# A change to a kernel

A Trainium2 kernel in Tile. Each change is traced through the code before it is run; then its result is given, and at the end why.

## The inputs

From the reference program:

~~~python
D_MODEL = 1024
BATCH = 1
SEQ = 512
DEPTH = 2
POOL_WIDTH = D_MODEL // 4
FOURIER_WIDTH = D_MODEL // 4
ATTN_WIDTH = D_MODEL // 2
POOL_WINDOWS = (2, 4, 8, 16)
N_POOL_GROUPS = len(POOL_WINDOWS)
POOL_GROUP_DIM = POOL_WIDTH // N_POOL_GROUPS
N_FOURIER_GROUPS = 4
FOURIER_GROUP_DIM = FOURIER_WIDTH // N_FOURIER_GROUPS
ATTN_HEADS = 4
ATTN_HEAD_DIM = ATTN_WIDTH // (2 * ATTN_HEADS)
ATTN_V_DIM = 2 * ATTN_HEAD_DIM
Q_BLOCK = 128
D_FF = 2816
IN_COLS = POOL_WIDTH + FOURIER_WIDTH + 3 * ATTN_WIDTH
NORM_EPS = 1e-6
HEAD_DIM = 64
N_HEADS_MOBA = 6
N_HEADS_DIL = 6
N_HEADS_MEM = 4
D_MOBA = N_HEADS_MOBA * HEAD_DIM
D_DIL = N_HEADS_DIL * HEAD_DIM
D_MEM = N_HEADS_MEM * HEAD_DIM
D_MIX = D_MOBA + D_DIL + D_MEM
D_IN = 4 * D_MOBA + 4 * D_DIL + 2 * D_MEM
N_MEM = 256
MOBA_BLOCK = 256
MOBA_TOPK = 3
MOBA_Q_CHUNK = 32
DIL_PATTERNS = ((128, 1), (512, 4), (2048, 16))
ROPE_THETA = 10000.0
EPS = 1e-6
_drawn_inputs = setup_inputs
def setup_inputs(seed=0):
    out = dict(first_inputs(seed))
    for name, value in second_inputs(seed + 1).items():
        if name != "x":
            out[name + "_2"] = value
    return out
def setup_inputs(seed=0):
    import zlib
    import numpy as np
    out = dict(_drawn_inputs(seed))
    spreads = {}
    factors = {'mem_2': 2.718, 'norm_g_2': 8.0, 'mem_norm_g_2': 8.0, 'qk_g_2': 8.0}
    for name, (base, spread) in spreads.items():
        noise = np.random.default_rng([zlib.crc32(name.encode()), seed]).standard_normal(out[name].shape)
        drawn = base * np.exp(spread * noise) if base else spread * noise
        out[name] = __import__('jax').numpy.asarray(drawn.astype(out[name].dtype))
    for name, factor in factors.items():
        out[name] = (out[name] * factor).astype(out[name].dtype)
    return out
~~~

## The kernel

This version passes the check below. Parts that the changes do not touch are left out, as marked.

~~~python
import itertools
import math
import numpy as np
import concourse.bass as _bass
import concourse.bacc as _bacc
import concourse.tile as _tile
from concourse import mybir as _mybir
from concourse.bass_utils import run_bass_kernel_spmd as _run
F = _mybir.dt.float32
R = _mybir.dt.float32r
ALU = _mybir.AluOpType
AF = _mybir.ActivationFunctionType
PSUM = _bass.MemoryType.PSUM
P = 128
T = 512
D = 1024
KT = 8
FF = 2816
FT = 22
NMEM = 256
EPS = 1e-6
BIG = 1e30
NTAP = 3e38
G_FFN1, G_MIX, G_FFN2 = 0, 16, 32
G_FINAL = 48
G_N2 = 56
G_MEM = 72
G_POOL = 88
G_HEAD = 92
G_QK = 100
G_COLS = 132
def lam_init_of(layer):
    return 0.8 - 0.6 * math.exp(-0.3 * layer)
class Kernel:
    def __init__(self, tc, a):
        self.tc, self.nc, self.a = tc, tc.nc, a
    def mm3(self, out, sh, sl, mh, ml, start, stop, skip=False):
        mm = self.nc.tensor.matmul
        kw = dict(skip_group_check=True) if skip else {}
        mm(out, sh, mh, start=start, stop=False, **kw)
        mm(out, sh, ml, start=False, stop=False, **kw)
        mm(out, sl, mh, start=False, stop=stop, **kw)
    def hi(self, out, src, scale=None):
        if scale is None:
            self.nc.scalar.copy(out, src)
        else:
            self.nc.scalar.activation(out, src, AF.Copy, scale=scale)
    def lo(self, eng, out, src, hi):
        eng.tensor_tensor(out, src, hi.bitcast(F), op=ALU.subtract)
    def stream(self, chunks):
        self.parts = [(c, lo, min(512, n - lo)) for c, (_, n) in enumerate(chunks) for lo in range(0, n, 512)]
        self.chunks = chunks
        self.ready = []
        self.pos = 0
    def prep(self):
# ... lines 56 to 60 left out
        if lo == 0:
            src, cols = self.chunks[c]
            self.wf = self.wp.tile([P, 1024], F, tag="wf", name="wf", bufs=2)
            nc.sync.dma_start(self.wf[:, :cols], src)
        wf = self.wf[:, lo:lo + n]
        wh = self.wp.tile([P, 512], R, tag="wh", name="wh", bufs=3)
        wl = self.wp.tile([P, 512], R, tag="wl", name="wl", bufs=3)
# ... lines 68 to 70 left out
    def weights(self):
        while len(self.ready) < 3 and self.pos < len(self.parts):
            self.prep()
        return self.ready.pop(0)
    def split_x(self, k, gcol):
        nc = self.nc
        g = self.gc[:, gcol + k:gcol + k + 1]
        xh = self.xp.tile([P, T], R, tag=f"xh{k}", name="xh")
        xl = self.xp.tile([P, T], R, tag=f"xl{k}", name="xl")
        self.hi(xh, self.x[k], scale=g)
        nc.vector.scalar_tensor_tensor(xl, self.x[k], g, xh.bitcast(F), op0=ALU.mult, op1=ALU.subtract)
        self.xh[k], self.xl[k] = xh, xl
    def add_square(self, src, n=T):
        nc = self.nc
        if self.nsq == 0:
            self.ss = self.sp.tile([P, T], F, tag="ss", name="ss", bufs=1)
            nc.scalar.activation(self.ss[:, :n], src, AF.Square)
        else:
            sq = self.sp.tile([P, T], F, tag="sq", name="sq", bufs=1)
            nc.scalar.activation(sq[:, :n], src, AF.Square)
            eng = nc.vector if self.nsq == KT - 1 else nc.gpsimd
            eng.tensor_tensor(self.ss[:, :n], self.ss[:, :n], sq[:, :n], op=ALU.add)
        self.nsq += 1
    def token_mean(self, src, rhs, nt, ncol):
        pm = self.ps.tile([P, 16], F, tag="tp", name="pm", bufs=2)
        for i in range(nt):
            self.nc.tensor.matmul(pm[:, i * ncol:(i + 1) * ncol], src[:, i * P:(i + 1) * P], rhs,
                                  start=True, stop=True)
        return pm
    def rsqrt(self, out, z):
        n = z.shape[-1]
        self.nc.gpsimd.tensor_tensor(out, z, self.mhalf[:, :n], op=ALU.pow)
    def spread(self, cols):
        pt = self.ps.tile([P, T], F, tag="tp", name="spread", bufs=2)
        for i, c in enumerate(cols):
            self.nc.tensor.transpose(pt[:, i * P:(i + 1) * P], c.to_broadcast([P, P]), self.ident)
        return pt
    def norm_stats(self, eps_z=None, want_R=True):
        nc = self.nc
        pm = self.token_mean(self.ss, self.oneD, 4, 1)
        self.nsq = 0
        z4 = self.sp.tile([P, 4], F, tag="z4", name="z4", bufs=2)
        if eps_z is None:
            nc.vector.tensor_scalar(z4, pm[:, :4], EPS, None, op0=ALU.add)
        else:
            nc.vector.scalar_tensor_tensor(z4, eps_z, EPS, pm[:, :4], op0=ALU.mult, op1=ALU.add)
        r4 = self.sp.tile([P, 4], F, tag="r4", name="r4", bufs=2)
        self.rsqrt(r4, z4)
        Rb = None
        if want_R:
            pt = self.spread([r4[:, i:i + 1] for i in range(4)])
            Rb = self.sp.tile([P, T], F, tag="R", name="R", bufs=2)
            nc.vector.tensor_copy(Rb, pt)
        return z4, r4, Rb
    def acc(self, shape=(P, T)):
        return self.ps.tile(list(shape), F, tag="acc", name="acc", bufs=3)
    def proj(self, rh=None, rl=None, n=KT, out=None):
        rh, rl = (self.xh, self.xl) if rh is None else (rh, rl)
        out = self.acc() if out is None else out
        for k in range(n):
            if k % 4 == 0:
                wh, wl = self.weights()
            c = slice(k % 4 * P, (k % 4 + 1) * P)
            self.mm3(out, wh[:, c], wl[:, c], rh[k], rl[k], k == 0, k == n - 1)
        return out
    def ffn(self, gnext, after):
        nc = self.nc
        _, _, Rb = self.norm_stats()
        hh, hl = [], []
        with self.tc.tile_pool(name="ffn", bufs=1) as fp:
            for f in range(FT):
                pg = self.proj()
                pu = self.ps.tile([P, T], F, tag="sc", name="up", bufs=2)
                self.proj(out=pu)
                g = fp.tile([P, T], F, tag="g", name="g", bufs=2)
                nc.vector.tensor_tensor(g, pg, Rb, op=ALU.mult)
                u = fp.tile([P, T], F, tag="u", name="u", bufs=2)
                nc.vector.tensor_tensor(u, pu, Rb, op=ALU.mult)
                nc.scalar.activation(g, g, AF.Silu)
                nc.gpsimd.tensor_tensor(u, u, g, op=ALU.mult)
                h = fp.tile([P, T], R, tag=f"hh{f}", name="hh")
                l = fp.tile([P, T], R, tag=f"hl{f}", name="hl")
                self.hi(h, u)
                self.lo(nc.gpsimd, l, u, h)
                hh.append(h)
                hl.append(l)
            for d in range(KT):
                po = self.proj(hh, hl, FT)
                nc.vector.scalar_tensor_tensor(self.x[d], po, 0.5, self.x[d], op0=ALU.mult, op1=ALU.add)
                after(d)
    def ffn_chunks(self, i):
        out = []
        for f in range(FT):
            out.append((self.a["wgu"][i, f, 0], 1024))
            out.append((self.a["wgu"][i, f, 1], 1024))
        for d in range(KT):
            for c0 in (0, 8, 16):
                n = (min(c0 + 8, FT) - c0) * P
                out.append((self.a["wdn"][i, d, :, c0 * P:c0 * P + n], n))
        return out
    def mix_chunks(self, l):
        a = self.a
        w = lambda *cs: [(a["wmi"][l, c], 1024) for c in cs]
        out = [(a["wmv"][l, c], 1024) for c in range(4)]
        out += w(4, 5, 6, 7, 2, 3, 8, 9)
        out += [(a["dft_c"], 256), (a["dft_t"][0], 1024), (a["dft_t"][1], 1024)]
        out += w(10, 11)
        out += [(a["dft_t"][2], 1024), (a["dft_t"][3], 1024), (a["fw"][l], 512)]
        out += w(0, 1) + [(a["poolw"][l], 256)]
        return out + [(a["wmo"][l, c], 1024) for c in range(KT)]
    def lam(self):
        nc = self.nc
        lv = self.sp.tile([P, 8], F, tag="lv", name="lv", bufs=1)
        nc.sync.dma_start(lv, self.a["lamv"])
        pr = self.sp.tile([P, 4], F, tag="pr", name="pr", bufs=1)
        nc.vector.tensor_tensor(pr, lv[:, 0:4], lv[:, 4:8], op=ALU.mult)
        ones = self.sp.tile([P, P], F, tag="sq", name="ones", bufs=1)
        nc.vector.memset(ones, 1.0)
        pe = self.ps.tile([P, 16], F, tag="tp", name="pm", bufs=2)
        nc.tensor.matmul(pe[:, :4], ones, pr, start=True, stop=True)
        e = self.sp.tile([P, 4], F, tag="el", name="el", bufs=1)
        nc.scalar.activation(e, pe[:, :4], AF.Exp)
        self.nlam = self.cp.tile([P, 2], F, name="nlam")
        for l in range(2):
            nc.vector.scalar_tensor_tensor(self.nlam[:, l:l + 1], e[:, 2 * l + 1:2 * l + 2], -lam_init_of(l),
                                           e[:, 2 * l:2 * l + 1], op0=ALU.add, op1=ALU.subtract)
        self.ghead = self.cp.tile([P, 8], F, name="ghead")
        for l in range(2):
            nc.vector.tensor_scalar(self.ghead[:, 4 * l:4 * l + 4], self.gc[:, G_HEAD + 4 * l:G_HEAD + 4 * l + 4],
                                    1.0 - lam_init_of(l), None, op0=ALU.mult)
    @staticmethod
    def weave(main, fill):
        for _ in main:
            next(fill, None)
        for _ in fill:
            pass
    def mix(self, l, after):
        nc, a = self.nc, self.a
        z4, r4, Rb = self.norm_stats()
        with self.tc.tile_pool(name="mix", bufs=1) as mp:
            yh, yl = [None] * KT, [None] * KT
            def y_tile(k):
                yh[k] = mp.tile([P, T], R, tag=f"yh{k}", name="yh")
                yl[k] = mp.tile([P, T], R, tag=f"yl{k}", name="yl")
            vps = [self.acc() for _ in range(3)] + [self.ps.tile([P, T], F, tag="o", name="o", bufs=1)]
            for k in range(KT):
                wh, wl = self.weights()
                for tt in range(4):
                    t = slice(tt * P, (tt + 1) * P)
                    self.mm3(vps[tt], self.xh[k][:, t], self.xl[k][:, t], wh, wl, k == 0, k == KT - 1)
            vh, vl = [], []
            for tt in range(4):
                h = mp.tile([P, T], R, tag=f"vh{tt}", name="vh")
                lo = mp.tile([P, T], R, tag=f"vl{tt}", name="vl")
# ... lines 225 to 228 left out
            def pair(tag, src, eng=nc.vector):
                h = mp.tile([P, T], R, tag=tag + "h", name=tag + "h", bufs=2)
                lo = mp.tile([P, T], R, tag=tag + "l", name=tag + "l", bufs=2)
                self.hi(h, src)
                self.lo(eng, lo, src, h)
                return h, lo
            def pooling():
                mm = []
                for i in range(2):
                    pa = self.proj()
                    af = mp.tile([P, 544], F, tag="af", name="af", bufs=1)
# ... lines 240 to 242 left out
                    s = mp.tile([P, 544], F, tag="f0", name="s0", bufs=2)
                    s2 = mp.tile([P, 544], F, tag="f0", name="s1", bufs=2)
                    def add(o, p0, c0, c1, src, b0, b1):
                        nc.gpsimd.tensor_tensor(o[p0:P, c0:c1], src[p0:P, c0 + b0:c1 + b0], src[p0:P, c0 + b1:c1 + b1],
                                                op=ALU.add)
# ... lines 248 to 254 left out
                    ic = mp.tile([P, T], F, tag="f1", name="icnt", bufs=2)
# ... lines 256 to 272 left out
            def fourier():
                fs = []
                for i in range(2):
                    pf = self.proj()
                    ff = mp.tile([P, T], F, tag="f0", name="ff", bufs=2)
# ... lines 278 to 283 left out
                for i in range(2):
                    for th in range(2):
                        gh = mp.tile([P, 2, 256], R, tag="yh" + slots[2 * i + th], name="gh")
                        gl = mp.tile([P, 2, 256], R, tag="yl" + slots[2 * i + th], name="gl")
# ... lines 288 to 319 left out
            def operands(h):
                q_s, kh_s, kl_s = [], [], []
                for which in range(2):
                    pq = self.proj()
                    f = mp.tile([P, T], F, tag="f0", name="qk", bufs=2)
                    nc.vector.scalar_tensor_tensor(f, pq, -0.125 if which == 0 else 1.0, Rb, op0=ALU.mult, op1=ALU.mult)
                    hi, lo = pair("i", f)
                    for j in range(2):
                        src = slice(64 * j, 64 * j + 64)
                        if which == 0:
                            s = mp.tile([P, T], R, tag=f"q{j}", name="q", bufs=2)
                            nc.sync.dma_start(s.bitcast(F)[0:64, :], hi.bitcast(F)[src, :])
                            nc.sync.dma_start(s.bitcast(F)[64:P, :], lo.bitcast(F)[src, :])
                            q_s.append(s)
                        else:
                            for part, lst, tag in ((hi, kh_s, "kh"), (lo, kl_s, "kl")):
                                s = mp.tile([P, T], R, tag=f"{tag}{j}", name=tag, bufs=2)
                                nc.sync.dma_start(s.bitcast(F)[0:64, :], part.bitcast(F)[src, :])
                                nc.sync.dma_start(s.bitcast(F)[64:P, :], part.bitcast(F)[src, :])
                                lst.append(s)
                    if which == 1:
                        ops[h] = (q_s, kh_s, kl_s)
                    yield
            def attend(h):
                q_s, kh_s, kl_s = ops[h]
                al = mp.tile([P, 896], F, tag="al", name="al", bufs=1)
                nc.sync.dma_start(al, a["alibi"][h])
                l0 = self.sp.tile([P, 4], F, tag="l0", name="l0", bufs=2)
                po = self.ps.tile([P, T], F, tag="o", name="o", bufs=1)
                hs = slice(h * P, (h + 1) * P)
                for half in range(2):
                    AH = mp.tile([P, 4, 256], R, tag="AH", name="AH", bufs=2)
                    AL = mp.tile([P, 4, 256], R, tag="AL", name="AL", bufs=2)
                    for ii in range(2):
                        i = 2 * half + ii
                        t = slice(i * P, (i + 1) * P)
                        ps_, ls = [], []
                        for j in range(2):
                            sc = self.ps.tile([P, T], F, tag="sc", name="sc", bufs=2)
                            nc.tensor.matmul(sc, q_s[j][:, t], kh_s[j], start=True, stop=False)
                            nc.tensor.matmul(sc, q_s[j][:, t], kl_s[j], start=False, stop=True)
                            p = mp.tile([P, T], F, tag=f"p{j}", name="p", bufs=2)
                            m = self.sp.tile([P, 1], F, tag="m", name="m", bufs=4)
                            nc.vector.tensor_tensor_reduce(p, sc, al[:, 384 - P * i:896 - P * i], 1.0, NTAP,
                                                           op0=ALU.add, op1=ALU.min, accum_out=m)
                            lt = l0[:, i:i + 1] if j == 0 else self.sp.tile([P, 1], F, tag="l1", name="l1", bufs=2)
                            nc.scalar.activation(p, p, AF.Exp, bias=m, scale=-1.0, accum_out=lt)
                            ps_.append(p)
                            ls.append(lt)
                        c = self.sp.tile([P, 1], F, tag="c", name="c", bufs=2)
                        nc.vector.reciprocal(c, ls[1])
                        nc.vector.scalar_tensor_tensor(c, ls[0], c, self.nlam[:, l:l + 1], op0=ALU.mult, op1=ALU.mult)
                        nc.vector.scalar_tensor_tensor(ps_[0], ps_[1], c, ps_[0], op0=ALU.mult, op1=ALU.add)
                        pt = self.ps.tile([P, 4, P], F, tag="tp", name="pt", bufs=2)
                        for kt in range(4):
                            nc.tensor.transpose(pt[:, kt], ps_[0][:, kt * P:(kt + 1) * P], self.ident)
                        o = slice(ii * P, (ii + 1) * P)
                        self.hi(AH[:, :, o], pt)
                        self.lo(nc.vector, AL[:, :, o], pt, AH[:, :, o])
                        if ii == 0:
                            yield
                    for kt in range(4):
                        self.mm3(po[:, half * 256:half * 256 + 256], vh[kt][:, hs], vl[kt][:, hs], AH[:, kt], AL[:, kt],
                                 half == 0 and kt == 0, half == 1 and kt == 3, skip=True)
                    if half == 0:
                        yield
                of = mp.tile([P, T], F, tag="f1", name="of", bufs=2)
                self.hi(of, po)
                sq = mp.tile([P, T], F, tag="p0", name="osq", bufs=2)
                nc.gpsimd.tensor_tensor(sq, of, of, op=ALU.mult)
                pm = self.token_mean(sq, self.oneV, 4, 1)
                w = self.sp.tile([P, 4], F, tag="hw", name="hw", bufs=2)
                nc.vector.tensor_tensor(w, l0, l0, op=ALU.mult)
                nc.vector.scalar_tensor_tensor(w, w, EPS, pm[:, :4], op0=ALU.mult, op1=ALU.add)
                rn = self.sp.tile([P, 4], F, tag="rn", name="rn", bufs=2)
                self.rsqrt(rn, w)
                pt = self.spread([rn[:, i:i + 1] for i in range(4)])
                nc.vector.scalar_tensor_tensor(of, of, self.ghead[:, 4 * l + h:4 * l + h + 1], pt, op0=ALU.mult, op1=ALU.mult)
                y_tile(4 + h)
                self.hi(yh[4 + h], of)
                self.lo(nc.vector, yl[4 + h], of, yh[4 + h])
                yield
            for _ in operands(0):
                pass
            fo, po_ = fourier(), pooling()
            some = lambda g, n: (x for _, x in zip(range(n), g))
            chain = itertools.chain
            self.weave(attend(0), chain(operands(1), some(fo, 2)))
            self.weave(attend(1), chain(operands(2), some(fo, 2)))
            self.weave(attend(2), chain(operands(3), fo))
            self.weave(attend(3), po_)
            self.out_proj(yh, yl, after)
    def out_proj(self, yh, yl, after):
        for d in range(KT):
            po = self.proj(yh, yl)
            self.nc.vector.tensor_tensor(self.x[d], po, self.x[d], op=ALU.add)
            after(d)
    STACKS, GATES = 7, 5
    GROUPS = (0, 3, 1, 2)
    def hyb_chunks(self, l):
        a = self.a
        ops, gates = [], []
        for g in range(4):
            o = [(a["w2q"][l, 4 * g + i], 1024) for i in range(4 if g < 3 else 2)]
            o += [(a["wkv"][l, c], 1024) for c in range(4)] if g == 3 else [(a["w2v"][l, g, c], 1024) for c in range(2)]
            ops.append(o)
            gates.append([(a["w2g"][l, 2 * g + i], 1024) for i in range(2)])
        out = list(ops[self.GROUPS[0]])
        for i, g in enumerate(self.GROUPS):
            out += gates[g] + (ops[self.GROUPS[i + 1]] if i < 3 else [])
        return out + [(a["w2o"][l, c], 1024) for c in range(KT)]
    def hyb(self, l, hp, stats, after):
        nc, a = self.nc, self.a
        z4, r4, Rb = stats
        yh, yl = [None] * KT, [None] * KT
        def y_tile(k):
            pool = hp if k < 4 else self.xp
            tg = "y" if k < 4 else "x"
            yh[k] = pool.tile([P, T], R, tag=f"{tg}h{k}", name="yh")
            yl[k] = pool.tile([P, T], R, tag=f"{tg}l{k}", name="yl")
        def qk_tiles(p1, p2, gcol, zz, nt, rope, sgn):
            n = nt * P
            tl = []
            sq = []
            for i, p in enumerate((p1, p2)):
                t = hp.tile([P, T], F, tag=f"T{i}", name="T", bufs=1)
                nc.scalar.activation(t[:, :n], p, AF.Copy, scale=self.gc[:, gcol + i:gcol + i + 1])
                s = hp.tile([P, T], F, tag=f"t{i}", name="sq2", bufs=1)
                nc.scalar.activation(s[:, :n], p, AF.Square)
                tl.append(t)
                sq.append(s)
            nc.gpsimd.tensor_tensor(sq[0][:, :n], sq[0][:, :n], sq[1][:, :n], op=ALU.add)
            pm = self.token_mean(sq[0], self.hsel, nt, 4)
            w = self.sp.tile([P, 4, 4], F, tag="qw", name="qw", bufs=2)
            nc.vector.scalar_tensor_tensor(w[:, :nt], zz[:, :nt].unsqueeze(2).to_broadcast([P, nt, 4]), EPS,
                                           pm[:, :4 * nt].rearrange("p (a b) -> p a b", b=4), op0=ALU.mult, op1=ALU.add)
            c = self.sp.tile([P, 16], F, tag="qc", name="qc", bufs=2)
            self.rsqrt(c[:, :4 * nt], w.rearrange("p a b -> p (a b)")[:, :4 * nt])
            cx = hp.tile([P, 16, 32], F, tag="cx", name="cx", bufs=1)
            nc.vector.tensor_copy(cx[:, :4 * nt], c[:, :4 * nt].unsqueeze(2).to_broadcast([P, 4 * nt, 32]))
            pc = self.ps.tile([P, T], F, tag="tp", name="pc", bufs=2)
            for i in range(nt):
                nc.tensor.transpose(pc[:, i * P:(i + 1) * P], cx[:, 4 * i:4 * i + 4].rearrange("p a b -> p (a b)"), self.ident)
            if rope:
                a1 = hp.tile([P, T], F, tag="t0", name="a1", bufs=1)
                a2 = hp.tile([P, T], F, tag="t1", name="a2", bufs=1)
                nc.vector.tensor_tensor(a1, tl[1], self.sin, op=ALU.mult)
                nc.gpsimd.tensor_tensor(a2, tl[0], self.sin, op=ALU.mult)
                nc.vector.tensor_tensor(tl[0], tl[0], self.cos, op=ALU.mult)
                nc.gpsimd.tensor_tensor(tl[1], tl[1], self.cos, op=ALU.mult)
                nc.vector.tensor_tensor(tl[0], tl[0], a1, op=ALU.subtract)
                nc.gpsimd.tensor_tensor(tl[1], tl[1], a2, op=ALU.add)
            hs, ls = [], []
            for i in range(2):
                nc.vector.scalar_tensor_tensor(tl[i][:, :n], tl[i][:, :n], sgn, pc[:, :n], op0=ALU.mult, op1=ALU.mult)
                h = hp.tile([P, T], R, tag=f"rh{i}", name="rh", bufs=1)
                lo = hp.tile([P, T], R, tag=f"rl{i}", name="rl", bufs=1)
                self.hi(h[:, :n], tl[i][:, :n])
                self.lo(nc.gpsimd, lo[:, :n], tl[i][:, :n], h[:, :n])
                hs.append(h)
                ls.append(lo)
            return hs, ls
        def stack(tag, parts, n):
            out = []
            for h in range(4):
                s = hp.tile([P, T], R, tag=tag, name=tag, bufs=self.STACKS)
                for j, p in enumerate(parts):
                    nc.sync.dma_start(s.bitcast(F)[32 * j:32 * j + 32, :n], p.bitcast(F)[32 * h:32 * h + 32, :n])
                out.append(s)
            return out
        def values(pv, rr, nt):
            vh, vl = self.vpad
            for tt in range(nt):
                src = pv[tt // 2][:, tt % 2].rearrange("p (h c) -> p h c", c=64)
                oh = vh[:, 448 * tt:448 * tt + 512].rearrange("p (h c) -> p h c", c=128)[:, :, 0:64]
                ol = vl[:, 448 * tt:448 * tt + 512].rearrange("p (h c) -> p h c", c=128)[:, :, 0:64]
                s = rr[:, tt:tt + 1]
                nc.scalar.activation(oh, src, AF.Copy, scale=s)
                nc.vector.scalar_tensor_tensor(ol, src, s, oh.bitcast(F), op0=ALU.mult, op1=ALU.subtract)
        def mem_kv(gq):
            pk = self.acc((P, 2, 256))
            pv = self.acc((P, 2, 256))
            ssm = hp.tile([P, T], F, tag="t0", name="mss", bufs=1)[:, :NMEM]
            for k in range(KT):
                mf = hp.tile([P, T], F, tag="p", name="mf", bufs=3)[:, :NMEM]
                nc.sync.dma_start(mf, a["memT"][k])
                gm = self.gc[:, G_MEM + 8 * l + k:G_MEM + 8 * l + k + 1]
                mh = hp.tile([P, T], R, tag=f"rh{k % 2}", name="mmh", bufs=1)[:, :NMEM]
                ml = hp.tile([P, T], R, tag=f"rl{k % 2}", name="mml", bufs=1)[:, :NMEM]
                nc.scalar.activation(mh, mf, AF.Copy, scale=gm)
                nc.vector.scalar_tensor_tensor(ml, mf, gm, mh.bitcast(F), op0=ALU.mult, op1=ALU.subtract)
                if k == 0:
                    nc.scalar.activation(ssm, mf, AF.Square)
                else:
                    nc.scalar.activation(mf, mf, AF.Square)
                    nc.gpsimd.tensor_tensor(ssm, ssm, mf, op=ALU.add)
                wh, wl = self.weights()
                for i in range(2):
                    c = slice(i * P, (i + 1) * P)
                    self.mm3(pk[:, i], wh[:, c], wl[:, c], mh, ml, k == 0 and i == 0, k == KT - 1 and i == 1, skip=True)
                for tt in range(2):
                    t = slice(tt * P, (tt + 1) * P)
                    self.mm3(pv[:, tt], mh[:, t], ml[:, t], wh[:, 256:512], wl[:, 256:512],
                             k == 0 and tt == 0, k == KT - 1 and tt == 1, skip=True)
            pm = self.token_mean(ssm, self.oneD, 2, 1)
            zm = self.sp.tile([P, 4], F, tag="zm", name="zm", bufs=1)
            nc.vector.tensor_scalar(zm[:, :2], pm[:, :2], EPS, None, op0=ALU.add)
            rm = self.sp.tile([P, 4], F, tag="rm", name="rm", bufs=1)
            self.rsqrt(rm[:, :2], zm[:, :2])
            kh, kl = qk_tiles(pk[:, 0], pk[:, 1], gq, zm, 2, False, 1.0)
            return kh, kl, pv, rm
        ops = [None] * 4
        gates = [None] * 4
        late = []
        def split_y(k, y):
            y_tile(k)
            self.hi(yh[k], y)
            self.lo(nc.vector, yl[k], y, yh[k])
        def operands(g):
            gq = G_QK + 16 * l + 4 * g
            p1 = self.proj()
            p2 = self.proj()
            qh, ql = qk_tiles(p1, p2, gq, z4, 4, g < 3, -0.125)
            qs = stack("q", (qh[0], qh[1], ql[0], ql[1]), T)
            yield
            if g == 3:
                kh, kl, pvm, rm = mem_kv(gq + 2)
            else:
                p1 = self.proj()
                p2 = self.proj()
                kh, kl = qk_tiles(p1, p2, gq + 2, z4, 4, True, 1.0)
            n = NMEM if g == 3 else T
            khs = stack("kh", (kh[0], kh[1], kh[0], kh[1]), n)
            kls = stack("kl", (kl[0], kl[1], kl[0], kl[1]), n)
            ops[g] = (qs, khs, kls)
            yield
            if g < 3:
                pv = [self.acc((P, 2, 256)) for _ in range(2)]
                for k in range(KT):
                    if k % 2 == 0:
                        wh, wl = self.weights()
                    w = slice(k % 2 * 256, (k % 2 + 1) * 256)
                    for tt in range(4):
                        t = slice(tt * P, (tt + 1) * P)
                        self.mm3(pv[tt // 2][:, tt % 2], self.xh[k][:, t], self.xl[k][:, t], wh[:, w], wl[:, w],
                                 k == 0 and tt % 2 == 0, k == KT - 1 and tt % 2 == 1, skip=True)
                values(pv, r4, 4)
            else:
                values([pvm], rm, 2)
            yield
        def gating(g):
            gates[g] = []
            for i in range(2):
                pg = self.proj()
                gt = hp.tile([P, T], F, tag="gate", name="gate", bufs=self.GATES)
                nc.vector.tensor_tensor(gt, pg, Rb, op=ALU.mult)
                nc.scalar.activation(gt, gt, AF.Silu)
                gates[g].append(gt)
            yield
        def attend(g, pos):
            qs, khs, kls = ops[g]
            vh, vl = self.vpad
            for pair in range(2):
                po = self.ps.tile([P, T], F, tag="o", name="o", bufs=1)
                l8 = self.sp.tile([P, 4, 2], F, tag="l8", name="l8", bufs=2)
                for hh in range(2):
# ... lines 586 to 588 left out
                    for half in range(2):
                        nk = 2 if (half == 0 or g == 3) else 4
                        AH = hp.tile([P, nk, 256], R, tag=f"AH{nk}", name="AH", bufs=1)
                        AL = hp.tile([P, nk, 256], R, tag=f"AL{nk}", name="AL", bufs=1)
                        for ii in range(2):
# ... lines 594 to 598 left out
                            sc = self.ps.tile([P, T], F, tag="sc", name="sc", bufs=2)
                            nc.tensor.matmul(sc[:, :nn], qs[h][:, t], khs[h][:, :nn], start=True, stop=False)
                            nc.tensor.matmul(sc[:, :nn], qs[h][:, t], kls[h][:, :nn], start=False, stop=True)
                            p = hp.tile([P, T], F, tag="p", name="p", bufs=3)
                            m = self.sp.tile([P, 1], F, tag="m", name="m", bufs=4)
                            if g < 3:
                                tab = self.causal if head < 6 else self.dil
                                nc.vector.tensor_tensor_reduce(p[:, :n], sc[:, :n], tab[:, 384 - P * i:384 - P * i + n], 1.0,
                                                               NTAP, op0=ALU.add, op1=ALU.min, accum_out=m)
                                src = p[:, :n]
                            else:
# ... lines 610 to 612 left out
                            pt = self.ps.tile([P, 4, P], F, tag="tp", name="pt", bufs=2)
# ... lines 614 to 621 left out
                        for kt in range(nk):
                            first = hh == 0 and half == 0 and kt == 0
                            last = hh == 1 and half == 1 and kt == nk - 1
                            c = slice(448 * kt + vs, 448 * kt + vs + P)
                            self.mm3(po[:, half * 256:half * 256 + 256], vh[:, c], vl[:, c], AH[:, kt], AL[:, kt],
                                     first, last, skip=True)
                    if hh == 0:
                        yield
                rl = self.sp.tile([P, 8], F, tag="rl8", name="rl8", bufs=2)
                nc.vector.reciprocal(rl, l8.rearrange("p a b -> p (a b)"))
                rx = hp.tile([P, 8, 64], F, tag="cx", name="rx", bufs=1)
                nc.vector.tensor_copy(rx, rl.unsqueeze(2).to_broadcast([P, 8, 64]))
                pr = self.ps.tile([P, T], F, tag="tp", name="pr", bufs=2)
                for i in range(4):
                    nc.tensor.transpose(pr[:, i * P:(i + 1) * P], rx[:, 2 * i:2 * i + 2].rearrange("p a b -> p (a b)"), self.ident)
                gt = gates[g][pair]
                nc.vector.tensor_tensor(gt, gt, pr, op=ALU.mult)
                nc.vector.tensor_tensor(gt, gt, po, op=ALU.mult)
                k = 2 * pos + pair
                if k in (4, 5):
                    late.append((k, gt))
                else:
                    split_y(k, gt)
                yield
        for _ in operands(self.GROUPS[0]):
            pass
        for pos, g in enumerate(self.GROUPS):
            nxt = operands(self.GROUPS[pos + 1]) if pos < 3 else iter(())
            for k, y in late:
                split_y(k, y)
            late.clear()
            self.weave(attend(g, pos), itertools.chain(gating(g), nxt))
        self.out_proj(yh, yl, after)
    def build(self, out):
        nc, tc, a = self.nc, self.tc, self.a
        from contextlib import ExitStack
        with ExitStack() as es:
            self.cp = es.enter_context(tc.tile_pool(name="const", bufs=1))
            self.xp = es.enter_context(tc.tile_pool(name="xp", bufs=1))
            self.sp = es.enter_context(tc.tile_pool(name="sp", bufs=1))
            self.wp = es.enter_context(tc.tile_pool(name="wp", bufs=1))
            self.ps = es.enter_context(tc.tile_pool(name="ps", bufs=1, space=PSUM))
            chunks = []
            for l in range(2):
                chunks += self.ffn_chunks(2 * l) + self.mix_chunks(l) + self.ffn_chunks(2 * l + 1)
            for l in range(2):
                chunks += self.hyb_chunks(l)
            self.stream(chunks)
            self.gc = self.cp.tile([P, G_COLS], F, name="gc")
            nc.sync.dma_start(self.gc, a["gcols"])
            self.x = []
            for k in range(KT):
                t = self.xp.tile([P, T], F, name=f"x{k}")
                nc.sync.dma_start(t, a["xT"][k])
                self.x.append(t)
            self.prep()
            self.ident = self.cp.tile([P, P], F, name="ident")
            nc.sync.dma_start(self.ident, a["ident"])
            self.hsel = self.cp.tile([P, 4], F, name="hsel")
            nc.sync.dma_start(self.hsel, a["hsel"])
            self.oneD = self.cp.tile([P, 1], F, name="oneD")
            nc.vector.memset(self.oneD, 1.0 / D)
            self.oneV = self.cp.tile([P, 1], F, name="oneV")
            nc.vector.memset(self.oneV, 1.0 / P)
            self.mhalf = self.cp.tile([P, 16], F, name="mhalf")
            nc.vector.memset(self.mhalf, -0.5)
            self.xh, self.xl = [None] * KT, [None] * KT
            self.nsq = 0
            self.lam()
            def normed(gcol):
                def f(d):
                    self.split_x(d, gcol)
                    self.add_square(self.x[d])
                return f
            for k in range(KT):
                normed(G_FFN1)(k)
            for l in range(2):
                self.ffn(None, normed(G_MIX + 8 * l))
                self.mix(l, normed(G_FFN2 + 8 * l))
                if l == 0:
                    self.ffn(None, normed(G_FFN1 + 8))
                else:
                    self.ffn(None, self.final_part)
            self.second(out)
    def final_part(self, d):
        nc = self.nc
        self.add_square(self.x[d])
        nc.scalar.activation(self.x[d], self.x[d], AF.Copy, scale=self.gc[:, G_FINAL + d:G_FINAL + d + 1])
        self.split_x(d, G_N2)
        sq = self.sp.tile([P, T], F, tag="sq", name="sq", bufs=1)
        if d == 0:
            self.ss2 = self.sp.tile([P, T], F, tag="R", name="ss2", bufs=2)
            nc.scalar.activation(self.ss2, self.x[d], AF.Square)
        else:
            nc.scalar.activation(sq, self.x[d], AF.Square)
            nc.gpsimd.tensor_tensor(self.ss2, self.ss2, sq, op=ALU.add)
    def second(self, out):
        nc, tc, a = self.nc, self.tc, self.a
        z1, _, R1 = self.norm_stats()
# ... lines 721 to 724 left out
        with tc.tile_pool(name="hyb", bufs=1) as hp:
            self.cos = hp.tile([P, T], F, name="cos")
            nc.sync.dma_start(self.cos, a["cos"])
            self.sin = hp.tile([P, T], F, name="sin")
            nc.sync.dma_start(self.sin, a["sin"])
            self.causal = hp.tile([P, T], F, name="causal")
            nc.sync.dma_start(self.causal, a["causal"])
            self.dil = hp.tile([P, T], F, name="dil")
            nc.sync.dma_start(self.dil, a["dil"])
            self.vpad = [hp.tile([P, 4 * 448 + 64], R, name=f"vpad{i}") for i in range(2)]
            for v in self.vpad:
                nc.gpsimd.memset(v.bitcast(F), 0.0)
            def normed(d):
                self.split_x(d, G_N2 + 8)
                self.add_square(self.x[d])
            self.hyb(0, hp, stats, normed)
            self.hyb(1, hp, self.norm_stats(), lambda d: nc.sync.dma_start(out[d], self.x[d]))
def _f32(x):
    return np.ascontiguousarray(np.asarray(x), dtype=np.float32)
def _tiles(w):
    k, n = w.shape
    return _f32(w.reshape(k // P, P, n // P, P).transpose(2, 1, 0, 3).reshape(n // P, P, k))
def _moving(w, per):
    k, n = w.shape
    return _f32(w.reshape(k // P // per, per, P, n).transpose(0, 2, 1, 3).reshape(k // P // per, P, per * n))
def _cols(v):
    return np.asarray(v).reshape(-1, P).T
def _tables():
# ... lines 753 to 766 left out
    inv = np.float32(10000.0) ** (-np.arange(half, dtype=np.float32) / np.float32(half))
    ang = np.arange(T, dtype=np.float32)[None, :] * inv.astype(np.float32)[:, None]
    c["cos"] = np.tile(np.cos(ang), (4, 1)).astype(np.float32)
    c["sin"] = np.tile(np.sin(ang), (4, 1)).astype(np.float32)
    n = np.arange(64)
    th = 2 * np.pi * ((n[:, None] * n[None, :]) % 64) / 64
    df = np.zeros((P, 256))
    for b in range(2):
# ... lines 775 to 778 left out
    n = np.arange(T)
    th = 2 * np.pi * ((n[:, None] * n[None, :]) % T) / T
    dt = np.concatenate([np.cos(th), -np.sin(th)], axis=1) / math.sqrt(T)
    c["dft_t"] = dt.reshape(4, P, 1024).astype(np.float32)
    ic = np.zeros((4, T), np.float32)
    t = np.arange(T)
    for g, w in enumerate((2, 4, 8, 16)):
        left = w // 2
        ic[g] = (1.0 / (np.minimum(t + w - left, T) - np.maximum(t - left, 0))).astype(np.float32)
    c["icnt"] = np.repeat(ic, 64, axis=0).reshape(2, P, T)
    return {k: _f32(v) for k, v in c.items()}
def _pack(inp):
    i = {k: np.asarray(v) for k, v in inp.items()}
    o = dict(_tables())
    o["xT"] = _f32(i["x"][0].T.reshape(KT, P, T))
    o["memT"] = _f32(i["mem_2"][0].T.reshape(KT, P, NMEM))
    gu, dn = [], []
    for l in range(2):
        for n in (1, 2):
            g = _tiles(i[f"ffn{n}_w_gate"][l])
            u = _tiles(i[f"ffn{n}_w_up"][l])
            gu.append(np.stack([g, u], axis=1))
            dn.append(_tiles(i[f"ffn{n}_w_down"][l]))
    o["wgu"], o["wdn"] = _f32(np.stack(gu)), _f32(np.stack(dn))
    wi = i["w_in"]
    o["wmv"] = np.stack([_moving(wi[l][:, 1536:2048], 2) for l in range(2)])
    cols = [0, 128, 256, 384] + [s for h in range(4) for s in (512 + 128 * h, 1024 + 128 * h)]
    idx = np.concatenate([np.arange(s, s + P) for s in cols])
    o["wmi"] = np.stack([_tiles(wi[l][:, idx]) for l in range(2)])
    o["wmo"] = np.stack([_tiles(i["w_out"][l]) for l in range(2)])
    pw = np.zeros((2, P, 256), np.float32)
    for l in range(2):
        for g in range(4):
            r = 64 * (g % 2)
            pw[l, r:r + 64, 128 * (g // 2) + r:128 * (g // 2) + r + 64] = i["pool_w"][l, g]
    o["poolw"] = pw
    o["fw"] = _f32(np.stack([_tiles(i["fourier_w"][l]).transpose(1, 0, 2).reshape(P, 512) for l in range(2)]))
    def qcol(h):
        return 64 * h if h < 6 else 1536 + 64 * (h - 6)
    def at(h, which):
        return (64 * h if h < 6 else 1536 + 64 * (h - 6)) + 384 * which
    w2 = i["w_in_2"]
    idx = []
    for g in range(3):
        for which in (0, 1):
            for half in (0, 32):
                for h in range(4 * g, 4 * g + 4):
                    idx.append(at(h, which) + half + np.arange(32))
    for half in (0, 32):
        for h in range(4):
            idx.append(3072 + 64 * h + half + np.arange(32))
    idx = np.concatenate(idx)
    o["w2q"] = np.stack([_tiles(w2[l][:, idx]) for l in range(2)])
    vi = [np.concatenate([at(h, 2) + np.arange(64) for h in range(4 * g, 4 * g + 4)]) for g in range(3)]
    o["w2v"] = np.stack([np.stack([_moving(w2[l][:, v], 4) for v in vi]) for l in range(2)])
    gi = np.concatenate([at(h, 3) + np.arange(64) for h in range(12)] + [3328 + np.arange(256)])
    o["w2g"] = np.stack([_tiles(w2[l][:, gi]) for l in range(2)])
    rows = np.concatenate([np.arange(256 * g, 256 * g + 256) for g in Kernel.GROUPS])
    o["w2o"] = np.stack([_tiles(i["w_out_2"][l][rows]) for l in range(2)])
    ki = np.concatenate([64 * h + half + np.arange(32) for half in (0, 32) for h in range(4)] + [256 + np.arange(256)])
    o["wkv"] = np.stack([_moving(i["w_mem_kv_2"][l][:, ki], 2) for l in range(2)])
    g = [_cols(i["ffn1_norm"]), _cols(i["mix_norm"]), _cols(i["ffn2_norm"]), _cols(i["final_norm"]), _cols(i["norm_g_2"]),
         _cols(i["mem_norm_g_2"]), _cols(i["pool_scale"]), _cols(i["attn_head_norm"])]
    for l in range(2):
        q = i["qk_g_2"][l]
        for gr in range(4):
            for which in range(2):
                for half in (0, 32):
                    rows = [(0 if h < 6 else 2 if h < 12 else 4) + which for h in range(4 * gr, 4 * gr + 4)]
                    g.append(np.concatenate([q[r, half:half + 32] for r in rows])[:, None])
    o["gcols"] = _f32(np.concatenate(g, axis=1))
    lv = np.zeros((P, 8), np.float32)
    for l in range(2):
        for j, (qn, kn) in enumerate((("lam_q1", "lam_k1"), ("lam_q2", "lam_k2"))):
            lv[:64, 2 * l + j] = i[qn][l]
            lv[:64, 4 + 2 * l + j] = i[kn][l]
    o["lamv"] = lv
    return o
def kernel(**inputs):
    arrays = _pack(inputs)
    nc = _bacc.Bacc("TRN2", target_bir_lowering=False, num_devices=1)
    aps = {k: nc.dram_tensor(k, v.shape, F, kind="ExternalInput").ap() for k, v in arrays.items()}
    out = nc.dram_tensor("out_0_dram", (KT, P, T), F, kind="ExternalOutput").ap()
    with _tile.TileContext(nc) as tc:
        Kernel(tc, aps).build(out)
    r = _run(nc, [arrays], core_ids=[0])
    y = np.asarray(r.results[0]["out_0_dram"])
    return np.ascontiguousarray(y.reshape(D, T).T).reshape(1, T, D)
~~~

## The check

Each version is built for the chip and then run in the instruction-level simulator with its race detector on. The run must end, and the outputs must be finite and agree with the reference within bounds. A version can fail by a data race, a semaphore race, a deadlock, NaN or inf, wrong values, a read of memory that it has not written, or a refusal by the build. The simulator fills memory that was never written with NaN and refuses most reads of bytes that still belong to an earlier tile. Tile gives a tile its slot at its first write; tiles of one tag take their slots in the order in which the code first writes them, while other ready work may be reordered; a deadlock over slots is found when the kernel is built.

## Change 1, to the kernel above

~~~diff
--- before.py
+++ after.py
@@ -133,6 +133,14 @@
             c = slice(k % 4 * P, (k % 4 + 1) * P)
             self.mm3(out, wh[:, c], wl[:, c], rh[k], rl[k], k == 0, k == n - 1)
         return out
+    def out_half(self, yh, yl, k0, after=None):
+        for d in range(KT):
+            if d % 2 == 0:
+                yield
+            po = self.proj(yh[k0:], yl[k0:], 4)
+            self.nc.vector.tensor_tensor(self.x[d], po, self.x[d], op=ALU.add)
+            if after is not None:
+                after(d)
     def ffn(self, gnext, after):
         nc = self.nc
         _, _, Rb = self.norm_stats()
@@ -177,7 +185,7 @@
         out += w(10, 11)
         out += [(a["dft_t"][2], 1024), (a["dft_t"][3], 1024), (a["fw"][l], 512)]
         out += w(0, 1) + [(a["poolw"][l], 256)]
-        return out + [(a["wmo"][l, c], 1024) for c in range(KT)]
+        return out + [(a["wmo"][l, h, c], 1024) for h in range(2) for c in range(4)]
     def lam(self):
         nc = self.nc
         lv = self.sp.tile([P, 8], F, tag="lv", name="lv", bufs=1)
@@ -407,36 +415,30 @@
             self.weave(attend(0), chain(operands(1), some(fo, 2)))
             self.weave(attend(1), chain(operands(2), some(fo, 2)))
             self.weave(attend(2), chain(operands(3), fo))
-            self.weave(attend(3), po_)
-            self.out_proj(yh, yl, after)
-    def out_proj(self, yh, yl, after):
-        for d in range(KT):
-            po = self.proj(yh, yl)
-            self.nc.vector.tensor_tensor(self.x[d], po, self.x[d], op=ALU.add)
-            after(d)
-    STACKS, GATES = 7, 5
+            self.weave(attend(3), chain(po_, self.out_half(yh, yl, 0)))
+            for _ in self.out_half(yh, yl, 4, after):
+                pass
+    STACKS, GATES = 6, 3
     GROUPS = (0, 3, 1, 2)
     def hyb_chunks(self, l):
         a = self.a
-        ops, gates = [], []
+        ops = []
         for g in range(4):
-            o = [(a["w2q"][l, 4 * g + i], 1024) for i in range(4 if g < 3 else 2)]
-            o += [(a["wkv"][l, c], 1024) for c in range(4)] if g == 3 else [(a["w2v"][l, g, c], 1024) for c in range(2)]
-            ops.append(o)
-            gates.append([(a["w2g"][l, 2 * g + i], 1024) for i in range(2)])
-        out = list(ops[self.GROUPS[0]])
-        for i, g in enumerate(self.GROUPS):
-            out += gates[g] + (ops[self.GROUPS[i + 1]] if i < 3 else [])
-        return out + [(a["w2o"][l, c], 1024) for c in range(KT)]
+            q = [(a["w2q"][l, 4 * g + i], 1024) for i in range(4 if g < 3 else 2)]
+            gate = [(a["w2g"][l, 2 * g + i], 1024) for i in range(2)]
+            kv = [(a["wkv"][l, c], 1024) for c in range(4)] if g == 3 else [(a["w2v"][l, g, c], 1024) for c in range(2)]
+            ops.append(q[:2] + gate + q[2:] + kv)
+        o = [[(a["w2o"][l, h, c], 1024) for c in range(4)] for h in range(2)]
+        g = self.GROUPS
+        return ops[g[0]] + ops[g[1]] + ops[g[2]] + ops[g[3]] + o[0] + o[1]
     def hyb(self, l, hp, stats, after):
         nc, a = self.nc, self.a
         z4, r4, Rb = stats
         yh, yl = [None] * KT, [None] * KT
         def y_tile(k):
-            pool = hp if k < 4 else self.xp
-            tg = "y" if k < 4 else "x"
-            yh[k] = pool.tile([P, T], R, tag=f"{tg}h{k}", name="yh")
-            yl[k] = pool.tile([P, T], R, tag=f"{tg}l{k}", name="yl")
+            pool, tag = (hp, "y") if k < 6 else (self.xp, "x")
+            yh[k] = pool.tile([P, T], R, tag=f"{tag}h{k}", name="yh")
+            yl[k] = pool.tile([P, T], R, tag=f"{tag}l{k}", name="yl")
         def qk_tiles(p1, p2, gcol, zz, nt, rope, sgn):
             n = nt * P
             tl = []
@@ -504,8 +506,8 @@
                 mf = hp.tile([P, T], F, tag="p", name="mf", bufs=3)[:, :NMEM]
                 nc.sync.dma_start(mf, a["memT"][k])
                 gm = self.gc[:, G_MEM + 8 * l + k:G_MEM + 8 * l + k + 1]
-                mh = hp.tile([P, T], R, tag=f"rh{k % 2}", name="mmh", bufs=1)[:, :NMEM]
-                ml = hp.tile([P, T], R, tag=f"rl{k % 2}", name="mml", bufs=1)[:, :NMEM]
+                mh = hp.tile([P, T], R, tag="mmh", name="mmh", bufs=1)[:, :NMEM]
+                ml = hp.tile([P, T], R, tag="mml", name="mml", bufs=1)[:, :NMEM]
                 nc.scalar.activation(mh, mf, AF.Copy, scale=gm)
                 nc.vector.scalar_tensor_tensor(ml, mf, gm, mh.bitcast(F), op0=ALU.mult, op1=ALU.subtract)
                 if k == 0:
@@ -530,7 +532,6 @@
             return kh, kl, pv, rm
         ops = [None] * 4
         gates = [None] * 4
-        late = []
         def split_y(k, y):
             y_tile(k)
             self.hi(yh[k], y)
@@ -541,6 +542,14 @@
             p2 = self.proj()
             qh, ql = qk_tiles(p1, p2, gq, z4, 4, g < 3, -0.125)
             qs = stack("q", (qh[0], qh[1], ql[0], ql[1]), T)
+            yield
+            gates[g] = []
+            for i in range(2):
+                pg = self.proj()
+                gt = hp.tile([P, T], F, tag="gate", name="gate", bufs=self.GATES)
+                nc.vector.tensor_tensor(gt, pg, Rb, op=ALU.mult)
+                nc.scalar.activation(gt, gt, AF.Silu)
+                gates[g].append(gt)
             yield
             if g == 3:
                 kh, kl, pvm, rm = mem_kv(gq + 2)
@@ -566,15 +575,6 @@
                 values(pv, r4, 4)
             else:
                 values([pvm], rm, 2)
-            yield
-        def gating(g):
-            gates[g] = []
-            for i in range(2):
-                pg = self.proj()
-                gt = hp.tile([P, T], F, tag="gate", name="gate", bufs=self.GATES)
-                nc.vector.tensor_tensor(gt, pg, Rb, op=ALU.mult)
-                nc.scalar.activation(gt, gt, AF.Silu)
-                gates[g].append(gt)
             yield
         def attend(g, pos):
             qs, khs, kls = ops[g]
@@ -638,20 +638,18 @@
                 nc.vector.tensor_tensor(gt, gt, pr, op=ALU.mult)
                 nc.vector.tensor_tensor(gt, gt, po, op=ALU.mult)
                 k = 2 * pos + pair
-                if k in (4, 5):
-                    late.append((k, gt))
-                else:
-                    split_y(k, gt)
+                split_y(k, gt)
                 yield
         for _ in operands(self.GROUPS[0]):
             pass
         for pos, g in enumerate(self.GROUPS):
-            nxt = operands(self.GROUPS[pos + 1]) if pos < 3 else iter(())
-            for k, y in late:
-                split_y(k, y)
-            late.clear()
-            self.weave(attend(g, pos), itertools.chain(gating(g), nxt))
-        self.out_proj(yh, yl, after)
+            if pos < 3:
+                fill = operands(self.GROUPS[pos + 1])
+            else:
+                fill = self.out_half(yh, yl, 0)
+            self.weave(attend(g, pos), fill)
+        for _ in self.out_half(yh, yl, 4, after):
+            pass
     def build(self, out):
         nc, tc, a = self.nc, self.tc, self.a
         from contextlib import ExitStack
@@ -805,7 +803,10 @@
     cols = [0, 128, 256, 384] + [s for h in range(4) for s in (512 + 128 * h, 1024 + 128 * h)]
     idx = np.concatenate([np.arange(s, s + P) for s in cols])
     o["wmi"] = np.stack([_tiles(wi[l][:, idx]) for l in range(2)])
-    o["wmo"] = np.stack([_tiles(i["w_out"][l]) for l in range(2)])
+    def halves(w):
+        t = _tiles(w).reshape(4, 2, P, 2, 512)
+        return _f32(t.transpose(3, 0, 2, 1, 4).reshape(2, 4, P, 1024))
+    o["wmo"] = np.stack([halves(i["w_out"][l]) for l in range(2)])
     pw = np.zeros((2, P, 256), np.float32)
     for l in range(2):
         for g in range(4):
@@ -834,7 +835,7 @@
     gi = np.concatenate([at(h, 3) + np.arange(64) for h in range(12)] + [3328 + np.arange(256)])
     o["w2g"] = np.stack([_tiles(w2[l][:, gi]) for l in range(2)])
     rows = np.concatenate([np.arange(256 * g, 256 * g + 256) for g in Kernel.GROUPS])
-    o["w2o"] = np.stack([_tiles(i["w_out_2"][l][rows]) for l in range(2)])
+    o["w2o"] = np.stack([halves(i["w_out_2"][l][rows]) for l in range(2)])
     ki = np.concatenate([64 * h + half + np.arange(32) for half in (0, 32) for h in range(4)] + [256 + np.arange(256)])
     o["wkv"] = np.stack([_moving(i["w_mem_kv_2"][l][:, ki], 2) for l in range(2)])
     g = [_cols(i["ffn1_norm"]), _cols(i["mix_norm"]), _cols(i["ffn2_norm"]), _cols(i["final_norm"]), _cols(i["norm_g_2"]),
~~~

### Trace

1. Hunks in order.
- `out_half`: a generator doing four-tile contractions into an `acc` tile, added into `self.x[d]`, with a `yield` before each even d.
- `mix_chunks`: `wmo` is indexed `[l, h, c]`.
- `mix` tail: the first half of the output is woven behind `po_`, and the second half is drained with `after`. `out_proj` goes. `STACKS` 7→6, `GATES` 5→3.
- `hyb_chunks`: gate weights move inside each group, after the first two q chunks.
- `y_tile`: k 4 and 5 move from `xp` to `hp`.
- `mem_kv`: `mh`, `ml` get their own tags `mmh`, `mml`.
- `late` and `gating` go. Gates are made inside `operands`.
- Driver loop: at pos 3 the fill is `out_half(yh, yl, 0)`.
- `_pack`: `halves` reorders both output weights.

2. Layout of `halves`. `_tiles` gives (8, 128, 1024), indexed by output tile d, partition, and k*128+n. The reshape is (4,2,P,2,512) = [c, j, p, h, 512] with d = 2c+j. The transpose (3,0,2,1,4) gives [h, c, p, j, 512], then (2,4,P,1024). `stream` cuts each chunk into parts at 0 and 512, so the part order is d = 0,1,…,7 within a half. `proj(..., 4)` calls `weights()` once, at k = 0; eight d take eight parts. Column slice k%4 of half h is row tile 4h+k, matching `yh[k0:]`. Start falls at k=0 and stop at k=3. The layout agrees.

3. Weight order in `hyb`. For g<3, `operands` makes q with 2 projections (4 parts), gates with 2, k with 2, then values with 4 parts. The list is `q[:2] + gate + q[2:] + kv`: 2, 2, 2, 2 chunks of two parts. For g=3, q takes 2 chunks, gates 2, and `mem_kv` calls `weights()` 8 times against 4 chunks. `q[2:]` is empty there. After the last group come o[0] and o[1]. In `mix`, `wmo` follows `poolw`, and `chain(po_, ...)` starts the first half only after pooling is exhausted. Consumption matches.

4. Is `yh[0:4]` complete before the first half reads it? The slice is taken when the generator resumes, not when it is created. In `hyb`, k = 2*pos+pair: pos 0 and 1 fill 0..3, long before pos 3. In `mix`, fourier is drained by the third weave and pooling precedes `out_half` in the chain. Their y_tile lines are left out; the old out_proj needed all eight entries set. `y_tile(4 + h)` gives 4..7 to attention, so 0..3 come from those two generators.

5. `x` in two additions. Half 0 adds into `x[d]` with `after=None`; half 1 adds again and calls `after(d)`. `split_x` and `add_square` see `x[d]` after both additions in program order, and Tile tracks that dependence. `nsq` still counts eight calls. Neither `attend` reads `x` in its printed lines. The sum's order changes only at fp32 rounding.

6. `y_tile(6)` takes tag `xh6` in `xp` while `xh[6]` was an input. The last readers of `xh` are in the value step of the last `operands`, drained by the weave at pos 2. At pos 3 the fill reads only `yh`, so the write at k=6 waits on earlier matmuls alone. K 4 and 5 are written at pos 2, while later operands still read `xh[4]`, `xh[5]`; they now lie in `hp` tags `yh4`, `yh5`. That closes the removal of `late`.

7. Can the return trip deadlock? In layer 0, `after(6)` creates a new `xh6` whose slot `yh[6]` holds, and d=7 still reads `yh[6]`. The first write of `xh6` must wait for d=7's matmuls. Those need a weight part, an `acc` slot and `yh[4:8]`, none depending on `xh6`. The add for d=6 and its square do not need it either. Other ready work may be reordered, so d=7 goes ahead. The wait ends.

8. Stacks at 6. Group one occupies slots 0..3. The next q tiles h=0,1 take 4 and 5; h=2,3 need two of the current heads released. At the first printed yield only the first head has been emitted, and q is now the first fill step rather than the second. So the fourth q tile can wait for a head emitted later: a forward wait. Does that head need anything behind the fourth DMA? Its `tp` tiles follow `pm` and `pc`, which are read by vector work before the stacks. `cx` is read by the transposes. `sc`, `p`, `AH` and `o` are not touched by the q step. `rh0..rl1` stay held by the DMA, but their next writer is the k step, after the third printed yield of `attend`. No cycle forms. The head index lines are left out. Kh and kl come in the third step, when earlier heads are already emitted.

9. Gates at 3. Current gates use slots 0 and 1, the next takes 2, and the one after waits for pair 0's gate. Its last reads are in `split_y`, now called directly before the pair's yield. The gate step is the second fill, after that yield. The held `pg` occupies one of three `acc` slots, and attention does not use `acc`. This closes.

10. Is `vpad` rewritten too early? Formerly the fill was gating, q, k, values; now it is q, gates, k, values. `values` remains the fourth step, after the fourth printed yield, when all four heads have emitted their reads.

11. `mmh`, `mml` with one buffer: trip k=1 waits for k=0's matmuls, which need only weights, `pk` and `pv`. On k=7 the same holds. `mf` shares tag `p` with attention, but its readers are scalar, vector and gpsimd work, and its release does not depend on a later head.

12. Space in bytes per partition during `hyb`. Stacks -6144, gates -4096, y +8192, `mmh`/`mml` +4096: net +2048. Pool `hyb`: four tables 8192, `vpad` 14848, T and t 8192, `cx` 2048, rh/rl 8192, stacks 36864, y 24576, `p` 6144, gate 6144, AH/AL 12288, mm 4096, giving 131584. `xp` 49152, `wp` 20480, `sp` 8192 plus about 1120 of small tiles, const about 1280. The total is about 211808. The Trainium skill's SBUF page gives about 208 KiB usable, 212992. About 1.1 KiB remains on the printed lines; left-out lines may hold more small tiles.

13. Operands: the additions use matmul into PSUM, a vector add with one PSUM input, and existing gate operations. The Trainium skill's PSUM page allows VectorE one tensor input from PSUM, and `x[d]` is in SBUF.

14. Forecast: no fault follows from the printed lines. The riskiest access is the new `xh6` write against `yh[6]`, closed by slot assignment at first write, since d=7's `proj(yh[k0:], yl[k0:], 4)` needs nothing from it. The tight space total is the main residual risk. The version is expected to pass.

Verdict before the run: it passes the check (chance of passing: 85 in 100).

### Result

The version passed the check.

## Why change 1 passed

A near version was refused by the build:

~~~text
ValueError: Not enough space for pool "hyb" with 130.5 kb per partition, max_allocated=0 in MemoryType.SB. There was 129.5 kb per partition left
  Pool allocated at kernel.py:723
  line 864, in kernel: Kernel(tc, aps).build(out)
  line 656, in build: with ExitStack() as es:
~~~

From that version to this one:

~~~diff
--- before.py
+++ after.py
@@ -419,5 +419,5 @@
             for _ in self.out_half(yh, yl, 4, after):
                 pass
-    STACKS, GATES = 6, 4
+    STACKS, GATES = 6, 3
     GROUPS = (0, 3, 1, 2)
     def hyb_chunks(self, l):
~~~

The tightest place is SBUF space. The change adds 8192 bytes to `hyb` for y tiles 4 and 5 and 4096 for `mmh` and `mml`. `STACKS, GATES = 6, 3` gives back 6144 bytes from three stack tags and 4096 from two gate buffers, so the pool grows by 2048.

The near version differs only in `GATES = 4`. One gate tile is 512 fp32, 2048 bytes per partition. Its message gives 130.5 kb needed and 129.5 left. One buffer less makes 128.5 kb, so 1.0 kb stays free. This is the same figure as the sum of the printed `hyb` tiles, 131584 bytes. The deciding rule comes from the message: a pool must fit what the earlier pools leave.

Three buffers must also suffice without a deadlock. The second gate of the next group waits for the current pair 0's gate. `split_y(k, gt)` now reads that gate before the pair's `yield`, and the gate step of `operands` follows that yield in the weave, so the release precedes the need. The starting kernel had five buffers and kept the gates for k 4 and 5 in `late`.

On a chip. No chip run of this version is shown, and a pass in the simulator leaves that open.

The trace in hindsight. Step 12 decided it: its 131584 bytes for `hyb` is 128.5 KiB, exactly the message's 130.5 kb less one 2 kb gate buffer. Its estimate of about 1.1 KiB spare was close to the 1.0 kb shown. Step 9 gave the other half, why three gates release in time. Steps 4 and 8 rested partly on left-out lines: the y tiles written by fourier and pooling, and the head index in `attend`. The pass settles for the build and simulator the doubt in step 12 about further small tiles, and the slot waits in steps 7 to 9. The closing step called the `xh6` write the riskiest access and the tight space total the main residual risk; the near version shows space as the narrow margin.

To carry over. When a change trades buffers between tags in a nearly full pool, add up the pool in bytes and check that the reduced tag's last reader is emitted before its next tile is needed, or, if it is emitted later, that it needs nothing behind that tile's first write.
